# A change to a kernel

A Trainium2 kernel in raw Bass. Each change is traced through the code before it is run; then its result is given, and at the end why.

## The inputs

From the reference program:

~~~python
D_MODEL = 2048
BATCH = 1
SEQ = 256
DEPTH = 1
CHUNK = 64
EPS = 1e-6
S5_GROUPS = 32
S5_GROUP_DIM = 16
S5_WIDTH = S5_GROUPS * S5_GROUP_DIM
S5_STATE = 64
S5_DT_MIN = 1e-3
S5_DT_MAX = 1e-1
HG_HEADS = 6
HG_DK = 128
HG_DV = 128
HG_KEY_WIDTH = HG_HEADS * HG_DK
HG_WIDTH = HG_HEADS * HG_DV
ML_HEADS = 4
ML_DH = 192
ML_WIDTH = ML_HEADS * ML_DH
ML_CONV = 4
MIX_WIDTH = S5_WIDTH + HG_WIDTH + ML_WIDTH
N_BRANCH = 3
FFN_DIM = 5632
FFN_CONV = 3
IN_WIDTHS = (S5_WIDTH,
             HG_KEY_WIDTH, HG_KEY_WIDTH,
             HG_WIDTH, HG_WIDTH,
             ML_WIDTH, ML_WIDTH, ML_WIDTH,
             ML_HEADS, ML_HEADS,
             N_BRANCH * D_MODEL)
IN_TOTAL = 12040
_first_inputs = first_inputs
_narrow_inputs = first_inputs
MLA_HEADS = 8
Q_LORA = 512
KV_LORA = 512
QK_NOPE = 128
QK_ROPE = 64
V_DIM = 128
ROPE_THETA = 10000.0
Q_BLOCK = 128
DIL_HEADS = 8
DIL_DIM = 128
DIL_PATTERNS = ((128, 1), (512, 4), (2048, 16))
DIL_BLOCK = 64
N_BRANCH_2 = 2
def setup_inputs(seed=0):
    out = dict(first_inputs(seed))
    for name, value in second_inputs(seed + 1).items():
        if name != "x":
            out[name + "_2"] = value
    return out
def setup_inputs(seed=0):
    import zlib
    import numpy as np
    out = dict(_drawn_inputs(seed))
    spreads = {}
    factors = {'g_mix_2': 8.0,
     'b_gate_2': 8.0,
     'g_cq_2': 8.0,
     'w_uq_2': 8.0,
     'g_ckv_2': 8.0,
     'w_ukv_2': 6.286,
     'g_q_nope_2': 8.0,
     'g_q_rope_2': 8.0,
     'g_k_nope_2': 8.0,
     'g_k_rope_2': 8.0,
     'g_q_dil_2': 64.0,
     'g_k_dil_2': 64.0,
     'w_o_mla_2': 6.285,
     'g_ffn_2': 29.765}
    for name, (base, spread) in spreads.items():
        noise = np.random.default_rng([zlib.crc32(name.encode()), seed]).standard_normal(out[name].shape)
        drawn = base * np.exp(spread * noise) if base else spread * noise
        out[name] = __import__('jax').numpy.asarray(drawn.astype(out[name].dtype))
    for name, factor in factors.items():
        out[name] = (out[name] * factor).astype(out[name].dtype)
    return out
~~~

## The kernel

This version passes the check below. Parts that the changes do not touch are left out, as marked.

~~~python
from contextlib import ExitStack
import numpy as np
import concourse.bass as bass
from concourse import mybir
F32 = mybir.dt.float32
R32 = mybir.dt.float32r
I32 = mybir.dt.int32
ALU = mybir.AluOpType
ACT = mybir.ActivationFunctionType
AX = mybir.AxisListType
P = 128
T = 256
TB = T // P
D = 2048
KT = D // P
# ... lines 16 to 61 left out
class Count:
# ... lines 63 to 66 left out
    def value(self):
        if self.i is None or self.per == 0:
            return self.base + self.k
        return self.i * self.per + (self.base + self.k)
# ... lines 71 to 75 left out
class Units:
    def __init__(self, landed, rounded, lowered, consumed, drained):
        self.pos = 0
        self.landed, self.rounded, self.lowered, self.consumed, self.drained = (
            [Count(s) for s in sems] for sems in (landed, rounded, lowered, consumed, drained))
    def next(self, drained=True, split=False):
# ... lines 82 to 84 left out
        before, free = self.consumed[s].value(), self.drained[s].value()
# ... lines 86 to 91 left out
        return s, self.landed[s].value(), before, self.consumed[s].value(), free
# ... lines 93 to 102 left out
    def skip(self, n, drained=True, split=False):
# ... lines 104 to 113 left out
    def all_drained(self):
        return [(c.sem, c.value()) for c in self.drained]
def build(nc, t, out):
    with ExitStack() as ctx:
        def sb(name, shape, dt=F32):
            return ctx.enter_context(nc.sbuf_tensor(name, shape, dt))
        def alias(name, base, shape, at=0, more=0):
            return nc.alloc_sbuf_tensor_at(name, shape, R32, offset=base + at * T * 4 + more)
        ring = sb("ring", [P, RING, UNIT])
        ring_base = nc.sbuf_base - RING * UNIT * 4
        xT = sb("xT", [P, KT, T])
        hT = sb("hT", [P, KT, T])
        hT_base = nc.sbuf_base - KT * T * 4
        vec = sb("vec", [P, VCOLS])
        cst = sb("cst", [P, 3, P])
        pick = sb("pick", [P, 3, 2 * HEADS - 1])
        w_if = sb("w_if", [P, KT, 32 + ML])
        ones = sb("ones", [P, P])
        acol = sb("acol", [P, TB, ML])
        lb = sb("lb", [P, 4, HG])
        s5c = sb("s5c", [P, 16, S5_STATES])
        s5p = sb("s5p", [P, S5_STEPS, 2, S5_STATES])
        small = sb("small", [P, 2, 8])
        xms = sb("xms", [P, T])
        xrs = sb("xrs", [P, T])
        xtmp = sb("xtmp", [P, T])
        sb("arena_pad", [P, -nc.sbuf_base % 128 // 4])
        ARENA = nc.sbuf_bytes_remaining // 4 // 16 * 16
        arena = sb("arena", [P, ARENA])
        arena_base = nc.sbuf_base - ARENA * 4
        def tiles(at, n):
            assert at + n * T <= ARENA, (at + n * T, ARENA)
            return arena[:, at:at + n * T].rearrange("p (k t) -> p k t", t=T)
        w_low = alias("w_low", ring_base, [P, RING, UNIT])
        w_high = alias("w_high", arena_base, [P, RING, UNIT], 94, W_SHIFT)
        mix_high, mix_low = (alias(f"mix_{n}", arena_base, [P, KT, T], a) for n, a in (("high", 46), ("low", 62)))
        in2_early = alias("in2_early", hT_base, [P, 8, 2, T])
        in2_mid = alias("in2_mid", arena_base, [P, 3, 2, T], 88)
        in2_next = alias("in2_next", arena_base, [P, 1, 2, T], 127)
        in2_late = alias("in2_late", arena_base, [P, KT - LATE, 2, T], 44)
# ... lines 154 to 161 stand in the diff
        up_early, up_late = alias("up_early", hT_base, [P, 8, 2, T]), alias("up_late", arena_base, [P, 8, 2, T], 78)
        ups = [part[:, k] for part in (up_early, up_late) for k in range(8)]
        acts_both = alias("acts_both", arena_base, [P, 2, FF_TILES, T], 0)
        acts_low, acts_high = acts_both[:, 0], acts_both[:, 1]
        MT = tiles(0, M_TILES)
        VN = arena[:, 34 * T:46 * T].rearrange("p (b h c) -> p b h c", b=TB, c=P)
        G = tiles(46 * T, 48)
        W = 94 * T
        CA, QH, KH = tiles(78 * T, 6), tiles(W + 6 * T, 6), tiles(W + 12 * T, 6)
        rows = arena[0:ML, W + 18 * T:W + 24 * T].rearrange("p (k t) -> p k t", t=T)
        MB, TH = tiles(W + 24 * T, 4), tiles(W + 28 * T, 4)
        PM = arena[:, 78 * T:84 * T].rearrange("p (h c) -> p h c", h=ML)
        HH, MSQ = CA, QH
        HK, HPR, HX1 = tiles(W, 6), tiles(W + 6 * T, 6), tiles(W + 12 * T, 6)
        HX0, HF, HQ = MT[:, CX0:CX0 + 6], MT[:, F0:F0 + 6], MT[:, Q0:Q0 + 6]
        PD = tiles(W + 18 * T, 6)
        PO = arena[:, W + 24 * T:W + 27 * T].rearrange("p (h c) -> p h c", h=HG)
        hmask = arena[:, W + 33 * T:W + 37 * T].bitcast(I32).rearrange("p (l c) -> p l c", l=8)
        HO, HSQ = HX1, HX0
        SR = tiles(W, S5_STATES)
        SI = tiles(OG0 * T, S5_STATES)
        turn_c, turn_s = tiles(W + 16 * T, 4), tiles(W + 20 * T, 4)
        tmp_r, tmp_i = tiles(W + 24 * T, 4), tiles(W + 28 * T, 4)
        GA = tiles(W + 33 * T, 4)
        powers = arena[:, 90 * T:94 * T].rearrange("p (j n a) -> p j n a", j=4, a=S5_SIDE)
        ACTS = tiles(0, FF_TILES)
        cv = tiles(127 * T, 4)
        sum2, square2 = arena[:, 129 * T:130 * T], arena[:, 130 * T:131 * T]
        final_rs, mix2_rs = arena[:, 52 * T:53 * T], arena[:, 53 * T:54 * T]
        P2 = tiles(0, 26)
        VD = arena[:, 26 * T:34 * T].rearrange("p (b h c) -> p b h c", b=TB, c=P)
        G2 = tiles(34 * T, 32)
        QN, QR, KN = tiles(66 * T, 8), tiles(74 * T, 4), tiles(78 * T, 8)
        VM = arena[:, 86 * T:94 * T].rearrange("p (b h c) -> p b h c", b=TB, c=P)
        LSQ, LMS, LRS = tiles(78 * T, 4), tiles(82 * T, 1), tiles(83 * T, 1)
        SQ, MS, RS = tiles(94 * T, 8), tiles(102 * T, 8), tiles(110 * T, 8)
        band = tiles(118 * T, 6)
        CQ, CKV, KR = P2[:, 0:4], P2[:, 4:8], P2[:, 8:10]
        QD, KD = P2[:, 10:18], P2[:, 18:26]
        OA = P2[:, 0:8]
# ... lines 202 to 204 left out
        bank = [ctx.enter_context(nc.psum_tensor(f"bank{i}", [P, 2, T], F32)) for i in range(8)]
# ... lines 206 to 212 left out
        drained = [sem(f"bank_drained{s}") for s in range(RING)]
# ... lines 214 to 220 left out
        dve_chain, act_chain = sem("dve_chain"), sem("act_chain")
        norm_squared, norm_summed = sem("norm_squared"), sem("norm_summed")
        norm_mean, norm_rooted, norm_done = sem("norm_mean"), sem("norm_rooted"), sem("norm_done")
# ... lines 224 to 270 left out
        squares = [xrs, xtmp]
        X_NORM = dict(src=xT, ms=xms, rs=xrs, groups=[None], n=D)
# ... lines 273 to 294 left out
        def _(sp):
            units = Units(landed, rounded, lowered, consumed, drained)
            gains = VAT["mix_norm"] + KT
            def load_x(g):
                sp.dma_start(xT[:, 4 * g:4 * g + 4], t["xT"][:, 4 * g:4 * g + 4]).then_inc(x_landed[g], 16)
# ... lines 300 to 363 left out
            for a, b in stores:
# ... lines 365 to 367 left out
                sp.dma_start(out[:, a:b], xT[:, a:b]).then_inc(x_stored, 16)
            sp.wait_ge(x_stored, 16 * len(stores))
        @block.tensor
        def _(pe):
# ... lines 372 to 375 left out
            norm = [0]
# ... lines 377 to 388 left out
            def unit_split(body, bank_used=True):
                s, _, _, _, free = units.next(split=True)
                pe.wait_ge(lowered[s], units.lowered[s].value())
                if bank_used and (not isinstance(free, int) or free > 0):
                    pe.wait_ge(drained[s], free)
                body(s).then_inc(consumed[s], 1)
            def rounds(n, body):
                with pe.Fori(0, n) as i:
                    units.enter(i)
                    for j in range(RING):
                        unit(body)
                units.leave(n)
            def rounds_split(n, body):
                with pe.Fori(0, n) as i:
                    units.enter(i, split=1)
                    for j in range(RING):
                        unit_split(body)
                units.leave(n)
            def mm3(o, s, c, high, low, first, last):
                c = slice(c * P, (c + 1) * P)
                mm(o, w_high[:, s, c], high, first, False)
                mm(o, w_high[:, s, c], low, False, False)
                return mm(o, w_low[:, s, c], high, False, last)
            def each(x):
                return [x[:, k] for k in range(KT)]
            def project_pairs(pairs, waits=None):
                def body(s):
                    for k in range(KT):
                        if waits:
                            waits(k)
                        c = slice(k * P, (k + 1) * P)
                        mm(bank[s][:], w_high[:, s, c], pairs[k], k == 0, False)
                        last = mm(bank[s][:, 0], w_low[:, s, c], pairs[k][:, 0], False, k == KT - 1)
                    return last
                return body
            def project_split(high, low, waits=None, at=0):
                def body(s):
                    for k in range(KT):
                        if waits:
                            waits(k)
                        last = mm3(bank[at + s][:, 0], s, k, high[k], low[k], k == 0, k == KT - 1)
# ... lines 430 to 444 stand in the diff
                return last
            def tokens(odd, high, low):
                banks = units.token_banks(odd)
                for s in banks:
                    pe.wait_ge(drained[s], units.drained[s].value())
                for q, kept in enumerate(units.token_flags(odd)):
                    s, _, _, _, _ = units.next(kept, True)
                    pe.wait_ge(lowered[s], units.lowered[s].value())
                    for b in range(TB):
                        o, tok = bank_row[banks[b]], slice(b * P, (b + 1) * P)
                        for j in range(4):
                            k, c = 4 * q + j, slice(512 * j, 512 * (j + 1))
                            mm(o, high[k][:, tok], w_high[:, s, c], k == 0, False)
                            mm(o, high[k][:, tok], w_low[:, s, c], False, False)
                            last = mm(o, low[k][:, tok], w_high[:, s, c], False, k == KT - 1)
                    last.then_inc(consumed[s], 1)
            def drained_all():
                for s, n in units.all_drained():
                    pe.wait_ge(s, n)
            raws = [0]
            def raw_unit(project, second=False):
                n = raws[0]
                raws[0] += 1
                def waits(k):
                    pe.wait_ge(raw_lowered, KT * n + k + 1)
                unit_split(project(waits))
                pe.wait_ge(raw_summed, (KT - 1) * raws[0])
                mm(bank[4][:, 0], ones[:], xms[:]).then_inc(norm_summed, 1)
                norm[0] += 1
                if second:
                    pe.wait_ge(raw_summed2, KT - 1)
                    mm(bank[5][:, 0], ones[:], sum2).then_inc(norm_summed, 1)
                    norm[0] += 1
            other_sums = [0]
            def sum_squares():
                n = NORMS[norm[0]]
                norm[0] += 1
                other_sums[0] += 1
                pe.wait_ge(norm_squared, other_sums[0])
# ... lines 484 to 494 left out
            def spread_rows():
                rows_ = NORMS[norm[0] - 1]["rows"]
                casts[0] += 1
                pe.wait_ge(norm_rows, casts[0])
                for h in range(rows_):
                    last = mm(bank[4 + h // 2][:, h % 2], spread(h, rows_), xrs[0:rows_])
                last.then_inc(norm_spread, 1)
            def rows_back():
                pe.wait_ge(norm_done, norm[0])
            def banks_back():
                pe.wait_ge(norm_mean, norm[0])
            def turn_factor():
                for b in range(TB):
                    c = slice(b * ML, (b + 1) * ML)
                    last = mm(bank[RING + 1][:, 1, c], xrs[0:ML, b * P:(b + 1) * P], ident[0:ML, 0:ML])
                last.then_inc(factor_turned, 1)
            def down(m):
                pe.wait_ge(acts_lowered, SPLIT_UP * (m + 1))
                with pe.Fori(0, 8) as i:
# ... lines 514 to 516 left out
                    for b in range(2):
                        pe.wait_ge(down_drained[b], down_free[b].value())
                        down_free[b].add()
                        for q in range(4):
                            s, _, _, _, _ = units.next(False, split=True)
                            pe.wait_ge(lowered[s], units.lowered[s].value())
# ... lines 523 to 535 left out
            mix_highs, mix_lows = each(mix_high), each(mix_low)
            unit_split(project_split(mix_highs, mix_lows, lambda k: pe.wait_ge(start_lowered, k + 1), at=RING))
            for j in range(1, RING):
                unit_split(project_split(mix_highs, mix_lows, at=RING))
                if j == 2:
                    norm[0] += 1
# ... lines 542 to 546 left out
            for j in range(RING):
                unit_split(project_split(mix_highs, mix_lows), bank_used=False)
            unit_split(project_split(mix_highs, mix_lows))
            pe.wait_ge(cst_landed, 48)
            pe.wait_ge(norm_done, 1)
            turn_factor()
            unit_split(project_split(mix_highs, mix_lows))
            for g in range(3):
                tokens(g % 2 == 1, mix_highs, mix_lows)
            rounds_split(6, project_split(mix_highs, mix_lows))
# ... lines 557 to 648 left out
            pe.wait_ge(norm_done, 3)
# ... lines 650 to 658 left out
                        last = mm(bank[4 + n][:, part], ring[r, s, c:c + P], MT[r, U0 + f])
                        if part:
                            last.then_inc(consumed[s] if f % 2 and n == 3 else s5_fed, 1)
                unit(project)
            rounds(4, project)
            unit(project)
            unit(project)
            s = take()
            for f in range(S5_TILES):
                pe.wait_ge(s5_states, f + 1)
                for part, st in enumerate((SR, SI)):
                    for n in range(4):
                        c = (S5_STATES * part + 4 * f + n) * S5_ROWS
                        o = bank[4 + f][S5_ROWS * n:S5_ROWS * (n + 1), part]
                        last = mm(o, ring[:, s, c:c + S5_ROWS], st[:, 4 * f + n])
            last.then_inc(consumed[s], 1)
            unit(project)
            pe.wait_ge(s5_gelu, 1)
            s = take()
            for f in range(S5_TILES):
                for k in range(S5_TILES):
                    c = (f * S5_TILES + k) * P
                    last = mm(bank[4 + f // 2][:, f % 2], ring[:, s, c:c + P], GA[:, k], k == 0, k == 3)
            last.then_inc(consumed[s], 1)
            unit(project)
            y = [(u_high[:, k], y_low[:, U0 + k]) for k in range(4)]
            for m, at in enumerate((Q0, O0)):
                y += [(y_high[:, 6 * m + k], y_low[:, at + k]) for k in range(6)]
            def branches(first):
                def body(s):
                    for o, lo, hi in ((bank[s][:, 1], 4, 10), (bank[RING + s][:, 0], 10, 16), (bank[s][:, 0], 0, 4)):
                        if first:
                            pe.wait_ge(y_lowered, 3 if lo == 0 else 2)
                            pe.wait_ge(s5_gate, 1)
                        for k in range(lo, hi):
                            last = mm3(o, s, k, *y[k], k == lo, k == hi - 1)
                    return last
                return body
            unit_split(branches(True))
# ... lines 698 to 704 stand in the diff
                unit_split(project_pairs(ups))
            rounds_split(21, project_pairs(ups))
# ... lines 707 to 719 stand in the diff
            banks_back()
            sum_squares()
            banks_back()
            def latent(src):
                def body(s):
                    for o in range(4):
                        for k in range(4):
                            c = (o * 4 + k) * P
                            last = mm(bank[s if o < 2 else 4 + s][:, o % 2], ring[:, s, c:c + P], src[:, k],
                                      k == 0, k == 3)
                    return last
                return body
            def latent_tokens(s):
                for b in range(TB):
                    for k in range(4):
                        last = mm(bank_row[s + 4 * b], CKV[:, k, b * P:(b + 1) * P],
                                  ring[:, s, k * 512:(k + 1) * 512], k == 0, k == 3)
                return last
            pe.wait_ge(norm_done, 7)
            for j in range(3):
                unit(latent(CQ))
            pe.wait_ge(norm_done, 8)
            for j in range(2):
                unit(latent(CKV))
            for j in range(2):
                unit(latent_tokens)
            drained_all()
            pe.wait_ge(h_normed, 2 * KT)
            unit(project)
            for j in range(6):
                sum_squares()
                unit(project)
                if j in (0, 4):
                    banks_back()
                else:
                    spread_rows()
                if j < 5:
                    unit(project)
                if j not in (0, 4):
                    rows_back()
            pe.wait_ge(norm_done, 14)
# ... lines 761 to 769 left out
                        last = mm(bank[4 + h % 2][:, b], QR[r, 2 + h // 4, c], KR[r, 1], False, True)
                    else:
                        last = mm(bank[4 + h % 2][:, b], QD[:, h - HEADS, c], KD[:, h - HEADS])
                last.then_inc(at_scored, 1)
            def output(h):
                pe.wait_ge(at_pt, h + 1)
                if h:
                    pe.wait_ge(at_kept, h)
                for b in range(TB):
                    last = mm(bank[7][:, 0], (VM if h < HEADS else VD)[:, b, h % HEADS], PS[h % 2][:, b],
                              b == 0, b == TB - 1)
                last.then_inc(at_out, 1)
            scores(0)
            for h in range(2 * HEADS):
                if h + 1 < 2 * HEADS:
                    scores(h + 1)
                if h:
                    output(h - 1)
                for _ in range(gates_beside(h)):
                    unit(project)
                pe.wait_ge(at_p, h + 1)
                if h:
                    pe.wait_ge(at_pt, h)
                for b in range(TB):
                    for c in range(TB):
                        last = nc.tensor.transpose(bank[6][:, c, b * P:(b + 1) * P],
                                                   ES[h % 2][:, b, c * P:(c + 1) * P], ident)
                last.then_inc(at_turned, 1)
            output(2 * HEADS - 1)
            y2 = [(y2_high[:, k], y2_low[:, k if k < HEADS else k + 2]) for k in range(KT)]
            def branches2(first):
                def body(s):
                    for k in range(KT):
                        if first:
                            pe.wait_ge(y2_lowered, k + 1)
                        last = mm3(bank[s][:, k // HEADS], s, k, *y2[k], k % HEADS == 0, k % HEADS == HEADS - 1)
                    return last
                return body
            unit_split(branches2(True))
# ... lines 809 to 815 stand in the diff
                unit_split(project_pairs(ups))
            rounds_split(21, project_pairs(ups))
            drained_all()
            down(1)
        @block.scalar
        def _(act):
            units = Units(landed, rounded, lowered, consumed, drained)
            chain = Count(act_chain)
            norm = [0]
            A = nc.scalar.activation
            def link(ins):
                ins.then_inc(act_chain, 1)
                chain.add()
                act.wait_ge(act_chain, chain.value())
            def drain(body):
                s, _, _, there, _ = units.next()
                act.wait_ge(consumed[s], there)
                body(s).then_inc(drained[s], 1)
            def rounds(n, body, split=0):
                with act.Fori(0, n) as i:
                    units.enter(i)
                    if split:
                        ahead.enter(i, drained=0, split=1)
                    for j in range(RING):
                        if split:
                            round_weights(UNIT)
                        drain(lambda s: body(s, i * RING + j))
                units.leave(n)
                if split:
                    ahead.leave(n)
            ahead = Units(landed, rounded, lowered, consumed, drained)
            def round_weights(cols):
                s, there, _, _, _ = ahead.next(False, split=True)
                act.wait_ge(landed[s], there)
                A(w_high[:, s, 0:cols], ring[:, s, 0:cols], ACT.Copy).then_inc(rounded[s], 1)
            def round_rounds(n, cols):
                with act.Fori(0, n) as i:
                    ahead.enter(i, drained=0, split=1)
                    for j in range(RING):
# ... lines 855 to 866 left out
            def round_merged(n, high, whole):
                s, _, _, _, free = units.next()
                act.wait_ge(drained[s], free + 1)
                A(high[:, n], whole[:, n], ACT.Copy).then_inc(merged_rounded, 1)
            def merge(high, whole, split):
                if not split:
                    ahead.skip(units.pos + KT - ahead.pos, False)
                for n in range(KT):
                    if split or n >= KT - AHEAD:
                        round_weights(UNIT)
                    if n:
                        round_merged(n - 1, high, whole)
                round_merged(KT - 1, high, whole)
            raws = [0]
            def square_raw(n):
                if n >= 2:
                    act.wait_ge(raw_summed, (KT - 1) * raws[0] + max(n - 2, 1))
                A(squares[n % 2][:], xT[:, n], ACT.Square).then_inc(raw_squared, 1)
            def round_raw(gain):
                norm[0] += 1
                for n in range(KT):
# ... lines 888 to 890 left out
                    A(ups[n][:, 0], xT[:, n], ACT.Copy, scale=v(gain, n)).then_inc(raw_rounded, 1)
                    square_raw(n)
                raws[0] += 1
            def round_down_raw():
                def high(n):
                    A(in2_high[n], xT[:, n], ACT.Copy, scale=s5c[:, 0, n:n + 1]).then_inc(raw_rounded, 1)
                act.wait_ge(gains_made, 1)
                for n in range(KT):
                    for q in range(4):
                        s, _, _, there, _ = units.next(False)
                        round_weights(DOWN * P if 4 * n + q + AHEAD < 4 * KT else UNIT)
                        if n == KT - 1 and q == 0:
                            act.wait_ge(consumed[s], there)
                            for k in range(LATE, KT - 1):
                                high(k)
                    act.wait_ge(down_drained[n % 2], 1 + n // 2 + 1)
                    if n < LATE or n == KT - 1:
                        high(n)
# ... lines 909 to 911 left out
                    A(square2 if n else sum2, xT[:, n], ACT.Square, scale=v("final_norm", n)).then_inc(raw_squared2, 1)
# ... lines 913 to 915 left out
            def square():
                n = NORMS[norm[0]]
                norm[0] += 1
                act.wait_ge(norm_done, norm[0] - 1)
                A(n["sq"], n["src"], ACT.Square).then_inc(norm_squared, 1)
            def root():
                n = NORMS[norm[0] - 1]
                act.wait_ge(norm_mean, norm[0])
                if "rows" in n:
                    m, r = xms[0:n["rows"]], xrs[0:n["rows"]]
                else:
                    m, r = ((n[k][:] if n[k] in (xms, xrs) else n[k]) for k in ("ms", "rs"))
# ... lines 928 to 932 left out
            for g in range(4):
                act.wait_ge(x_landed[g], 16)
                for k in range(4 * g, 4 * g + 4):
                    A(mix_high[:, k], xT[:, k], ACT.Copy, scale=v("mix_norm", k)).then_inc(start_rounded, 1)
                if g == 0:
                    round_weights(UNIT)
            for g in range(4):
# ... lines 940 to 942 left out
                A(hT[:, c], xT[:, c], ACT.Square).then_inc(start_squared, 1)
            round_weights(UNIT)
            norm[0] += 1
# ... lines 946 to 1053 left out
            act.wait_ge(norm_done, 3)
# ... lines 1055 to 1075 left out
            merge(out_high, G, True)
# ... lines 1077 to 1080 left out
            def copy_half():
                p = (units.pos - 1) % RING
                act.wait_ge(drained[p], units.drained[p].value())
# ... lines 1084 to 1086 left out
            def pair_round(i, cols, late, first=False):
                for j in range(2):
                    round_weights(cols[2 * j])
                    if first and j == 0:
                        root()
                        act.wait_ge(norm_done, norm[0])
                    copy_half()
                    if late[j]:
                        act.wait_ge(ff_done, acts.value())
# ... lines 1096 to 1098 left out
                    act.wait_ge(conv_made, convs.value())
# ... lines 1100 to 1113 left out
            def feed_forward():
# ... lines 1115 to 1121 left out
                act.wait_ge(consumed[(units.pos - 1) % RING], units.consumed[(units.pos - 1) % RING].value())
                A(acts_high[:, SPLIT_UP:last], ACTS[:, SPLIT_UP:last], ACT.Copy).then_inc(acts_rounded, 1)
                act.wait_ge(ff_done, acts.value())
# ... lines 1125 to 1127 left out
            for j in range(2):
                round_weights(UNIT)
                norm[0] += 1
# ... lines 1131 to 1206 left out
            merge(out2_high, G2, True)
# ... lines 1208 to 1213 left out
        def _(dve):
# ... lines 1215 to 1217 left out
            norm = [0]
            M, ADD, SUB, MAX, MIN = ALU.mult, ALU.add, ALU.subtract, ALU.max, ALU.min
            def link(ins):
                ins.then_inc(dve_chain, 1)
                chain.add()
                dve.wait_ge(dve_chain, chain.value())
            def stt(o, a, s, b, op0=M, op1=M, **kw):
                return V.scalar_tensor_tensor(out=o, in0=a, scalar=s, in1=b, op0=op0, op1=op1, **kw)
            def tt(o, a, b, op=M):
                return V.tensor_tensor(o, a, b, op)
            ahead = Units(landed, rounded, lowered, consumed, drained)
            def lower_weights(cols):
                s, _, _, _, _ = ahead.next(False, split=True)
                dve.wait_ge(rounded[s], ahead.rounded[s].value())
                tt(w_low[:, s, 0:cols], ring[:, s, 0:cols], w_high[:, s, 0:cols].bitcast(F32), SUB)\
                    .then_inc(lowered[s], 1)
            def reciprocal_root():
                n = NORMS[norm[0]]
                norm[0] += 1
                dve.wait_ge(norm_summed, norm[0])
# ... lines 1238 to 1246 left out
                dve.wait_ge(norm_rooted, norm[0])
                refine(ms, rs, xtmp[:] if one else n["sq"][:, 0:G_])
# ... lines 1249 to 1256 left out
            def row_factors():
                n = NORMS[norm[0]]
                norm[0] += 1
                casts[0] += 1
                dve.wait_ge(norm_summed, norm[0])
                ms, rs, tmp = xms[0:n["rows"]], xrs[0:n["rows"]], xtmp[0:n["rows"]]
                V.tensor_scalar(ms, bank[4][0:n["rows"], 0], 1.0 / n["n"], EPS, M, ADD).then_inc(norm_mean, 1)
                dve.wait_ge(norm_rooted, norm[0])
# ... lines 1265 to 1280 left out
            for k in range(KT):
                dve.wait_ge(start_rounded, k + 1)
                stt(mix_low[:, k], xT[:, k], v("mix_norm", k), mix_high[:, k].bitcast(F32), M, SUB)\
# ... lines 1284 to 1293 left out
            norm[0] += 1
            dve.wait_ge(norm_summed, norm[0])
            V.tensor_scalar(xms[:], bank[RING][:, 1], 1.0 / D, EPS, M, ADD).then_inc(norm_mean, 1)
            lower_weights(UNIT)
            dve.wait_ge(norm_rooted, norm[0])
            refine(xms[:], xrs[:], xtmp[:])
            V.tensor_copy(xtmp[:, 0:1], xrs[:, 0:1]).then_inc(norm_done, 1)
# ... lines 1301 to 1349 left out
            def s5_table(j, k):
                tmp = xtmp[:].rearrange("p (n a) -> p n a", a=S5_SIDE)
# ... lines 1352 to 1389 left out
            def empty(u):
# ... lines 1391 to 1393 left out
                tt(MT[:, n], bank[s + RING if u < RING else s][:, 0], xrs[:]).then_inc(drained[s], 1)
            MIX = 46
            for u in range(MIX):
# ... lines 1397 to 1420 left out
                if u >= MIX - KT:
                    k = u - (MIX - KT)
                    stt(hT[:, k], xT[:, k], v("mix_norm", k), xrs[:]).then_inc(h_normed, 1)
# ... lines 1424 to 1483 left out
            tt(MT[:, O0:O0 + 6], HH, MT[:, O0:O0 + 6]).then_inc(norm_done, 1)
            dve.wait_ge(norm_done, 2)
# ... lines 1486 to 1523 left out
            tt(HQ, HO, MT[:, OG0:OG0 + 6]).then_inc(norm_done, 1)
            dve.wait_ge(norm_done, 3)
# ... lines 1526 to 1592 left out
            def merge(g, high, low, split):
# ... lines 1594 to 1597 left out
                def lower_merged(n):
                    dve.wait_ge(merged_rounded, KT * base + n + 1)
                    tt(low[:, n], g[:, 0, n], high[:, n].bitcast(F32), SUB).then_inc(merged_lowered, 1)
                for n in range(KT):
                    s, _, _, there, free = units.next()
                    if split or n >= KT - AHEAD:
                        lower_weights(UNIT)
                    if n > 1:
                        lower_merged(n - 2)
                    if n == KT - 1:
                        lower_merged(n - 1)
                    dve.wait_ge(consumed[s], there)
                    pair = tt(g[:, 0:2, n], g[:, 0:2, n], bank[s][:])
                    if last_bank:
                        pair.then_inc(dve_chain, 1)
                        chain.add()
                        pair = tt(g[:, 2, n], g[:, 2, n], bank[RING + s][:, 0])
                    link(pair)
                    last = tt(g[:, 0, n], g[:, 0, n], g[:, 1, n], ADD)
                    if last_bank:
                        link(last)
                        last = tt(g[:, 0, n], g[:, 0, n], g[:, 2, n], ADD)
                    last.then_inc(drained[s], 1)
                    if n == KT - 1:
                        dve.wait_ge(drained[s], free + 1)
                lower_merged(KT - 1)
            raws = [0]
            def lower_raw(n, high, low, gain):
                dve.wait_ge(raw_rounded, KT * raws[0] + n + 1)
                stt(low, xT[:, n], gain, high.bitcast(F32), M, SUB).then_inc(raw_lowered, 1)
            def sum_raw(n):
                if n == 0:
                    return
                dve.wait_ge(raw_squared, KT * raws[0] + n + 1)
                if n > 1:
                    dve.wait_ge(raw_summed, (KT - 1) * raws[0] + n - 1)
                tt(xms[:], squares[0][:] if n == 1 else xms[:], squares[n % 2][:], ADD).then_inc(raw_summed, 1)
            def residual_raw(gain):
                for n in range(KT):
# ... lines 1637 to 1643 stand in the diff
                    if n == KT - 1:
                        dve.wait_ge(drained[s], free + 1)
                lower_raw(KT - 1, ups[KT - 1][:, 0], ups[KT - 1][:, 1], v(gain, KT - 1))
                sum_raw(KT - 1)
                raws[0] += 1
            def raw_root():
                rs = reciprocal_root()
                V.tensor_copy(xtmp[:, 0:1], rs[:, 0:1]).then_inc(norm_done, 1)
                dve.wait_ge(norm_done, norm[0])
            def sum_raw2(n):
                if n:
                    dve.wait_ge(raw_squared2, n + 1)
                    if n > 1:
                        dve.wait_ge(raw_summed2, n - 1)
                    tt(sum2, sum2, square2, ADD).then_inc(raw_summed2, 1)
            def down_raw():
                def low(n):
                    lower_raw(n, in2_high[n], in2_low[n], s5c[:, 0, n:n + 1])
                for n in range(KT):
                    b = n % 2
                    for q in range(4):
                        s, _, _, there, _ = units.next(False)
                        lower_weights(DOWN * P if 4 * n + q + AHEAD < 4 * KT else UNIT)
                        if n == KT - 1 and q == 1:
                            for k in range(LATE, KT - 1):
                                low(k)
                    dve.wait_ge(consumed[s], there)
                    link(tt(xT[:, n], xT[:, n], bank[4 + b][:, 0], ADD))
                    tt(xT[:, n], xT[:, n], bank[4 + b][:, 1], ADD).then_inc(down_drained[b], 1)
                    if n < LATE or n == KT - 1:
                        low(n)
                    sum_raw(n)
                    sum_raw2(n)
                raws[0] += 1
            def down(after):
                def turn(i, cols):
                    for b in range(2):
                        for q in range(4):
                            s, _, _, there, _ = units.next(False)
# ... lines 1683 to 1686 left out
                        x = xT[:, bass.ds(n, 1)]
# ... lines 1688 to 1698 left out
            merge(G.rearrange("p (m n) t -> p m n t", n=KT), out_high, out_low, True)
# ... lines 1700 to 1702 left out
            pairs, convs, acts = Count(silu_pair), Count(conv_made), Count(acts_rounded)
            halves = Count(half_copied)
            def convolved(n, half, o, s):
                def w(c):
                    return vec[:, bass.ds(n * 4 + (VAT["ffn_conv"] + c), 1)]
                x = xtmp[:]
                halves.add()
                dve.wait_ge(half_copied, halves.value())
                tt(x, bank[s][:, 0], xms[:], ADD).then_inc(drained[s], 1)
                dve.wait_ge(drained[s], units.drained[s].value())
                link(tt(x, x, xrs[:]))
# ... lines 1714 to 1717 left out
            def made_half(last, half):
                if half == 0:
                    last.then_inc(conv_made, 1)
                    convs.add()
                    dve.wait_ge(conv_made, convs.value())
                else:
                    link(last)
            def scaled(n, half, o, s):
                halves.add()
                dve.wait_ge(half_copied, halves.value())
                tt(o, bank[s][:, 0], xms[:], ADD).then_inc(drained[s], 1)
                dve.wait_ge(drained[s], units.drained[s].value())
                made_half(tt(o, o, xrs[:]), half)
            def pair_round(i, cols, made, first=False):
                for j in range(2):
# ... lines 1733 to 1739 left out
                    pairs.add()
                    dve.wait_ge(silu_pair, pairs.value())
                    tt(ACTS[:, bass.ds(i * 2 + j, 1)], cv[:, 2 * j:2 * j + 1], cv[:, 2 * j + 1:2 * j + 2])\
                        .then_inc(ff_done, 1)
            def feed_forward(made, links):
                acts.add(SPLIT_UP)
                pair_round(0, [UNIT] * RING, made, first=True)
                with dve.Fori(0, 20) as i:
                    units.enter(i)
                    ahead.enter(i, drained=0, split=1)
                    chain.enter(i, links)
                    pairs.enter(i, 2)
                    halves.enter(i, RING)
                    convs.enter(i, 2)
                    pair_round(i + 1, [UNIT] * RING, made)
                units.leave(20)
                ahead.leave(20)
                chain.leave(20)
                pairs.leave(20)
                halves.leave(20)
                convs.leave(20)
                pair_round(21, [UNIT] * 2 + [DOWN * P] * 2, made)
                for part in (slice(SPLIT_UP, FF_TILES - 2), slice(FF_TILES - 2, FF_TILES)):
                    acts.add()
                    dve.wait_ge(acts_rounded, acts.value())
                    tt(acts_low[:, part], ACTS[:, part], acts_high[:, part].bitcast(F32), SUB)\
                        .then_inc(last_acts_lowered, 1)
            feed_forward(convolved, 14)
            dve.wait_ge(gains_made, 1)
            down_raw()
            base = units.pos
            lower_weights(UNIT)
            norm[0] += 1
            dve.wait_ge(norm_summed, norm[0])
            V.tensor_scalar(xms[:], bank[4][:, 0], 1.0 / D, EPS, M, ADD).then_inc(norm_mean, 1)
            lower_weights(UNIT)
            dve.wait_ge(norm_rooted, norm[0])
            refine(xms[:], xrs[:], xtmp[:], to=final_rs)
            V.tensor_copy(xtmp[:, 0:1], final_rs[:, 0:1]).then_inc(norm_done, 1)
            norm[0] += 1
            dve.wait_ge(norm_summed, norm[0])
            link(tt(xms[:], final_rs, final_rs))
            link(stt(xms[:], bank[5][:, 0], 1.0 / D, xms[:], M, M))
            V.tensor_scalar(xms[:], xms[:], EPS, None, ADD).then_inc(norm_mean, 1)
            lower_weights(UNIT)
            dve.wait_ge(norm_rooted, norm[0])
# ... lines 1786 to 1798 stand in the diff
            ahead.skip(8, False, split=True)
            drained_all()
            for src, gain in ((CQ, "g_cq"), (CKV, "g_ckv")):
                rs = reciprocal_root()
                for k in range(4):
                    last = stt(src[:, k], src[:, k], v(gain, k), rs[:, 0])
                last.then_inc(norm_done, 1)
            dve.wait_ge(x_normed, KT)
            for k in range(KT):
                stt(hT[:, k], xT[:, k], v("g_mix", k), mix2_rs).then_inc(h_normed, 1)
            units.skip_tokens(2)
            units.skip(7)
            drained_all()
            cos, sin = band[:, 4:5], band[:, 5:6]
            def rope(x1, x2, n):
                c, s = cos.broadcast_to([P, n, T]), sin.broadcast_to([P, n, T])
                a, b, c2 = MS[:, 0:n], MS[:, 2:2 + n], MS[:, 4:4 + n]
                link(tt(a, x1, c))
                link(tt(b, x2, s))
                link(tt(c2, x1, s))
                link(tt(x1, a, b, SUB))
                link(tt(b, x2, c))
                tt(x2, c2, b, ADD).then_inc(norm_done, 1)
            def heads(x, gain):
                row_factors()
                for j in range(HEADS // 2):
                    last = stt(x[:, 2 * j:2 * j + 2], x[:, 2 * j:2 * j + 2], v(gain), bank[4 + j][:])
                last.then_inc(norm_done, 1)
            rs = reciprocal_root()
            for half in range(2):
                last = stt(KR[:, half], KR[:, half], v("g_k_rope", half), rs[:, 0])
            link(last)
            dve.wait_ge(band_landed, 16)
            rope(KR[:, 0:1], KR[:, 1:2], 1)
            heads(QD, "g_q_dil")
            heads(KD, "g_k_dil")
            skip(1)
            heads(QN, "g_q_nope")
            rs = reciprocal_root()
# ... lines 1838 to 1845 left out
            dve.wait_ge(norm_done, 14)
# ... lines 1847 to 1881 left out
            merge(G2.rearrange("p (m n) t -> p m n t", n=KT), out2_high, out2_low, True)
# ... lines 1883 to 1886 left out
        def _(pool):
            ahead = Units(landed, rounded, lowered, consumed, drained)
            acts = Count(acts_rounded)
            def lower(low, whole, high):
                return nc.gpsimd.tensor_tensor(low, whole, high.bitcast(F32), ALU.subtract)
            def lower_acts():
                with pool.Fori(0, SPLIT_UP) as i:
                    acts.enter(i, 1)
                    acts.add()
                    pool.wait_ge(acts_rounded, acts.value())
# ... lines 1897 to 1900 left out
            def lower_weights():
                s, _, _, _, _ = ahead.next(False, split=True)
                pool.wait_ge(rounded[s], ahead.rounded[s].value())
# ... lines 1904 to 1935 left out
def host_layout(g):
# ... lines 1937 to 2012 left out
    a["xT"] = np.ascontiguousarray(g["x"][0].T.reshape(KT, P, T).transpose(1, 0, 2))
# ... lines 2014 to 2044 left out
~~~

## The check

Each version is built for the chip and then run in the instruction-level simulator with its race detector on. The run must end, and the outputs must be finite and agree with the reference within bounds. A version can fail by a data race, a semaphore race, a deadlock, NaN or inf, wrong values, a read of memory that it has not written, or a refusal by the build. The simulator fills memory that was never written with NaN and refuses most reads of bytes that still belong to an earlier tile.

## Change 1, to the kernel above

~~~diff
--- before.py
+++ after.py
@@ -154,8 +154,9 @@
         in2 = [part[:, k] for part, n in ((in2_early, 8), (in2_mid, 3), (in2_next, 1), (in2_late, KT - LATE))
                for k in range(n)]
         in2_high, in2_low = [x[:, 0] for x in in2], [x[:, 1] for x in in2]
-        out_high, out_low = (alias(f"out_{n}", arena_base, [P, KT, T], a) for n, a in (("high", 28), ("low", 46)))
-        out2_high, out2_low = (alias(f"out2_{n}", arena_base, [P, KT, T], a) for n, a in (("high", 18), ("low", 34)))
+        out_both = alias("out_both", arena_base, [P, 2, KT + 2, T], 28)
+        out2_both = alias("out2_both", arena_base, [P, 2, KT, T], 18)
+        out_high, out_low, out2_high, out2_low = out_both[:, 0], out_both[:, 1], out2_both[:, 0], out2_both[:, 1]
         y_high, y_low = alias("y_high", arena_base, [P, 12, T], 4), alias("y_low", arena_base, [P, M_TILES, T], 0)
         u_high = alias("u_high", hT_base, [P, S5_TILES, T])
         y2_high, y2_low = alias("y2_high", arena_base, [P, KT, T], 66), alias("y2_low", arena_base, [P, 26, T], 0)
@@ -430,15 +431,16 @@
                     return last
                 return body
             merges = [0]
-            def merged_out(high, low):
+            def merged_out(both):
                 n = merges[0]
                 merges[0] += 1
                 def waits(k):
                     pe.wait_ge(merged_lowered, KT * n + k + 1)
-                unit_split(project_split(high, low, waits))
+                pairs = [both[:, :, k] for k in range(KT)]
+                unit_split(project_pairs(pairs, waits))
                 for j in range(3):
-                    unit_split(project_split(high, low))
-                rounds_split(3, project_split(high, low))
+                    unit_split(project_pairs(pairs))
+                rounds_split(3, project_pairs(pairs))
             def project(s):
                 for k in range(KT):
                     last = mm(bank[s][:, 0], ring[:, s, k * P:(k + 1) * P], hT[:, k], k == 0, k == KT - 1)
@@ -698,7 +700,7 @@
             for j in range(3):
                 unit_split(branches(False))
             rounds_split(3, branches(False))
-            merged_out(each(out_high), each(out_low))
+            merged_out(out_both)
             drained_all()
             raw_unit(lambda waits: project_pairs(ups, waits))
             for j in range(3):
@@ -707,13 +709,13 @@
             down(0)
             for b in range(2):
                 pe.wait_ge(down_drained[b], 1 + KT // 2)
-            raw_unit(lambda waits: project_split(in2_high, in2_low, waits), second=True)
-            unit_split(project_split(in2_high, in2_low))
-            rounds_split(2, project_split(in2_high, in2_low))
+            raw_unit(lambda waits: project_pairs(in2, waits), second=True)
+            unit_split(project_pairs(in2))
+            rounds_split(2, project_pairs(in2))
             banks_back()
             rows_back()
             turn_factor()
-            rounds_split(4, project_split(in2_high, in2_low))
+            rounds_split(4, project_pairs(in2))
             tokens(False, in2_high, in2_low)
             sum_squares()
             tokens(True, in2_high, in2_low)
@@ -809,7 +811,7 @@
             for j in range(3):
                 unit_split(branches2(False))
             rounds_split(3, branches2(False))
-            merged_out(each(out2_high), each(out2_low))
+            merged_out(out2_both)
             drained_all()
             raw_unit(lambda waits: project_pairs(ups, waits))
             for j in range(3):
@@ -1637,7 +1639,8 @@
                     s, _, _, there, free = units.next()
                     lower_weights(UNIT)
                     dve.wait_ge(consumed[s], there)
-                    tt(xT[:, n], xT[:, n], bank[s][:, 0], ADD).then_inc(drained[s], 1)
+                    link(tt(xT[:, n], xT[:, n], bank[s][:, 0], ADD))
+                    tt(xT[:, n], xT[:, n], bank[s][:, 1], ADD).then_inc(drained[s], 1)
                     if n:
                         lower_raw(n - 1, ups[n - 1][:, 0], ups[n - 1][:, 1], v(gain, n - 1))
                         sum_raw(n - 1)
@@ -1786,13 +1789,17 @@
             refine(xms[:], xrs[:], xtmp[:], to=mix2_rs)
             link(tt(xrs[:], final_rs, mix2_rs))
             V.tensor_copy(xtmp[:, 0:1], xrs[:, 0:1]).then_inc(norm_done, 1)
+            dve.wait_ge(norm_done, norm[0])
             IN2 = 26
             for u in range(IN2):
                 while ahead.pos - base < min(IN2, max(u + AHEAD + 1, 5)):
                     lower_weights(UNIT)
                 s, _, _, there, _ = units.next()
                 dve.wait_ge(consumed[s], there)
-                tt(P2[:, u], bank[s][:, 0], xrs[:]).then_inc(drained[s], 1)
+                tt(P2[:, u], bank[s][:, 0], xrs[:])
+                tt(xtmp[:], bank[s][:, 1], xrs[:]).then_inc(drained[s], 1)
+                dve.wait_ge(drained[s], units.drained[s].value())
+                link(tt(P2[:, u], P2[:, u], xtmp[:], ADD))
                 if 6 <= u < 6 + KT:
                     k = u - 6
                     stt(xT[:, k], xT[:, k], v("final_norm", k), final_rs).then_inc(x_normed, 1)
~~~

### Trace

1. The hunks, in order.
 - Aliases: `out_both` [P,2,KT+2,T] at tile 28 and `out2_both` [P,2,KT,T] at 18; the four old names become slices.
 - `merged_out` takes one paired tensor and uses `project_pairs`, writing both halves of `bank[s]`.
 - First `merged_out(out_both)` call.
 - The 26 in2 units on the PE move from `project_split` to `project_pairs`.
 - Second `merged_out(out2_both)` call.
 - `residual_raw`: two linked adds into `xT`, the second increments `drained[s]`.
 - IN2 loop on DVE: a new wait on `norm_done`, two products, `xtmp` as temporary, a wait on `drained`, a linked add.

2. Alias addresses. `alias` places bytes at `base + at*T*4`. `out_both[:,0]` starts at tile 28. One plane is KT+2 = 18 tiles, so `out_both[:,1]` starts at 46, the old `out_low` address. The view ends at tile 64, inside an arena that reaches past 131. `out2_both`: 18 and 18+16 = 34, the old values. Both match.

3. Do the padding tiles 44 and 45 (and 62, 63) get read? `pairs = [both[:, :, k] for k in range(KT)]` has k ≤ 15, reaching 28..43 and 46..61. Writers are `A(high[:, n], ...)` and `tt(low[:, n], ...)` with n ≤ 15. The unused tiles are never touched through this name.

4. Legality of the moving operand. Its shape is [P,2,256] with a plane step of 18*256 = 4608 elements, below 32768, and partitions still come from dim 0. It streams 512 columns, and the output `bank[s][:]` is 512 fp32 = 2 KiB, exactly one bank. Both limits hold. `in2` items are `part[:, k]`, also [P,2,T], the form `ups` already has.

5. Arithmetic and flags. In `project_pairs`, k=0 issues `mm(bank[s][:], w_high, pair, True, False)`: the whole bank's bits clear and both halves are overwritten. Then `w_low * high` adds into half 0. For k=1..15 everything accumulates. The result is half 0 = wh·h + wl·h and half 1 = wh·l. Their sum is the three terms of `mm3`. The last matmul, on half 0, increments `consumed[s]`; the Trainium skill's tensor-engine page says matmuls complete in program order, so half 1 is complete as well. `last_mm` is missing on half 1, which by the PSUM page has no effect on hardware; the `ups` consumers already read half 1 of such a group.

6. Is each pair complete when read? `waits(k)` requires `merged_lowered >= KT*n+k+1`. `lower_merged(n)` increments that after waiting for `merged_rounded`, so high and low are both written. In the in2 case `raw_lowered` is incremented by `lower_raw`, which waits for `raw_rounded`. Later units run after the first one's waits on the same engine.

7. Does half 1 of a bank still hold unread data at first reuse? Before `merged_out`, `branches` filled `bank[s][:,1]`; DVE `merge` reads `bank[s][:]`, links it, and then increments `drained[s]`. `unit_split` waits `drained[s] >= free`. Before in2, half 1 belongs to the up products. `convolved` and `scaled` wait for `half_copied` before the add that increments `drained[s]`, so the ACT copy is finished by then. Closed on both sides.

8. Every consumer of the changed units needs half 1. `merged_out` units are drained by `residual_raw`: 1+3+12 = 16 = KT. In2 units number 1+1+8+16 = 26 = IN2. Neither count shifts, and both drains now add half 1. `turn_factor` writes bank 5 and the sums use banks 4 and 5, outside banks 0..3.

9. `residual_raw`: `link(tt(xT, xT, bank[s][:,0]))` increments `dve_chain` and waits before the second add reads `xT`. The second add carries `drained[s]`, so a reader keyed to `drained` gets the final value. The loop is Python-unrolled, so `chain.add()` counts each of the 16 new links exactly; the later `chain.enter(i, 14)` starts from the updated base, since 14 is the number of links per trip and the feed-forward body is unchanged.

10. IN2 loop, first trip. Before it, `V.tensor_copy(xtmp[:, 0:1], xrs[:, 0:1]).then_inc(norm_done, 1)` writes xtmp. The new `dve.wait_ge(norm_done, norm[0])` follows. Is the value attainable? The PE waits 7 for CQ, which is the norm after this one, so six increments have been issued here: start, two in the mixers, the raw norm before the up products, final, mix2. DVE's norm count is the same six. The wait is met by the copy itself, and xtmp is free.

11. u=0: the first product writes `P2[:,0]` with no increment; the second writes xtmp and increments `drained[0]`. Does waiting for the second cover the first? VectorE is a strict FIFO, and the same cover is relied upon in the KR lines: two `stt` calls, `link(last)`, then `rope` reads both halves. `units.drained[s].value()` after `next()` is free+1, the form used in `convolved`. So the wait precedes `tt(P2, P2, xtmp, ADD)`, which thus reads settled data.

12. Middle and last trips: at u=13 (s position advanced by one) xtmp is rewritten, but u=12's `link` waited for its read. u=25 is the same. `drained` still gets one increment per unit, after both bank reads. No deadlock arises, because the DVE waits only on its own issued instructions.

13. Does another engine use xtmp here? ACT's `squares[1]` is xtmp, but its last write is in the down phase and `sum_raw(15)` waited for it. The next `square_raw` belongs to the following feed-forward. PE's `turn_factor` reads xrs, which this loop only reads. The neighbouring `stt` on xT touches neither xtmp nor P2.

14. P2 is now final only after `drained`. Who reads it? PE `latent` waits `norm_done >= 7`, after DVE scales CQ. QD and KD norms follow earlier `norm_done` values, which DVE issues after the whole loop, so KD's u=25 is covered. The first square, of CQ (u=0..3), sits in ACT lines left out; `square()` itself only waits `norm_done >= 6`. If ACT waits for the drains of the last units, the linked adds of u≤3 come earlier on DVE and are complete. If it waited just for unit 3's drain, a race would exist. The printed lines do not decide this, so it stays a residual risk only.

15. DVE's own reads of CQ in `stt(src[:, k], ...)` come after links. The weight lowering in `ahead` is unchanged.

16. Weighing: no printed line gives a fault. The riskiest new access is the reuse of xtmp and P2 in the IN2 loop, closed by `dve.wait_ge(drained[s], units.drained[s].value())`, the `link`, and the added wait on `norm_done`. The forecast is a pass, with the unseen ACT wait before CQ's square as the main doubt.

Verdict before the run: it passes the check (chance of passing: 82 in 100).

### Result

The version passed the check. It also gave the right result on a Trainium2 chip.

## Why change 1 passed

A near version failed with a data race:

~~~text
RaceCondition: Single-core race (core 0)
WRITE(xtmp) without proper synchronization with prior op WRITE(xtmp) which is DVE instruction #1527, but this WRITE is only synchronized with DVE instructions through #1526.
Prior Instruction I-11091 : DVE TensorCopy wait:S[dve_chain]>=719 out=[dt.float32@xtmp_set:[[256, 128], [1, 1]]] in=[dt.float32@xrs_set:[[256, 128], [1, 1]]]  update:S[norm_done]++1
Current Instruction I-11094 : DVE TensorTensor out=[dt.float32@xtmp_set:[[256, 128], [1, 256]]] in=[dt.float32@bank0_set+256:[[512, 128], [1, 256]], dt.float32@xrs_set:[[256, 128], [1, 256]]] op=AluOpType.mult  update:S[bank_drained0]++1
~~~

From that version to this one:

~~~diff
--- before.py
+++ after.py
@@ -1790,4 +1790,5 @@
             link(tt(xrs[:], final_rs, mix2_rs))
             V.tensor_copy(xtmp[:, 0:1], xrs[:, 0:1]).then_inc(norm_done, 1)
+            dve.wait_ge(norm_done, norm[0])
             IN2 = 26
             for u in range(IN2):
~~~

The place most easily broken is `xtmp` at the first IN2 trip. The norm code ends with `V.tensor_copy(xtmp[:, 0:1], xrs[:, 0:1]).then_inc(norm_done, 1)`, and the new drain `tt(xtmp[:], bank[s][:, 1], xrs[:])` overwrites the same column. The added `dve.wait_ge(norm_done, norm[0])` has DVE wait for that copy.

The near version lacks only that line. Its message pairs I-11091, the TensorCopy that increments `norm_done`, with I-11094, the TensorTensor from `bank0` that increments `bank_drained0`. The copy's own wait, `dve_chain>=719`, matches the preceding `link(tt(xrs[:], ...))`, so DVE is known complete only through #1526, while the copy is #1527.

The deciding rule comes from the message: two DVE writes of the same bytes need a completed wait or an explicit drain between them, and queue order does not count. The Trainium skill's VectorE page says the pipeline drain does not make a same-engine read-after-write safe; it reports no write-after-write case, and the near version was not run on a chip.

Later trips are ordered by the wait on `drained[s]` after both products and by the `link` on the add that reads `xtmp`. In `residual_raw`, `link` orders the two adds into `xT`.

The trace in hindsight. The forecast was right. Step 10 decided it: it found the copy into `xtmp`, the added wait, and a target of 6 that the copy itself meets; the recount start, two mixers, raw, final, mix2 gives 6. The unit counts 1+3+12 = 16 and 1+1+8+16 = 26 also hold.

Step 12 is false in "the DVE waits only on its own issued instructions": the loop also waits on `consumed[s]`, incremented by the PE, and on `rounded[s]`, incremented by ACT, through `lower_weights`. Only the new waits are DVE's own.

Step 14 rested on left-out ACT lines before the CQ square. The simulator pass settles that doubt for the checker.

To carry over. When a drain starts to use a shared scratch tile as a temporary, find the last write of that tile on the same engine, even a one-column marker copy, and check that a wait that covers it, or an explicit drain, stands before the first new write.
